# A change to a kernel

A Trainium2 kernel in Tile. Each change is traced through the code before it is run; then its result is given, and at the end why.

## The inputs

From the reference program:

~~~python
D_MODEL = 1024
BATCH = 1
SEQ = 2048
DEPTH = 1
DEC_BATCH = 8
DEC_SEQ = 1
PAST_LEN = 16384
PAGE_SIZE = 128
H_A = 4
DK = D_MODEL // 8
DV = D_MODEL // 8
QK_DIM = H_A * DK
V_DIM = H_A * DV
QKV_DIM = 2 * QK_DIM + V_DIM
CONV_A = 4
DELTA_CHUNK = 64
H_B = 4
D_B = D_MODEL // 8
SGU_DIM = H_B * D_B
SGU_CHUNK = 128
OFF_Z = QKV_DIM
OFF_BETA = OFF_Z + V_DIM
OFF_ALPHA = OFF_BETA + H_A
OFF_U = OFF_ALPHA + H_A
OFF_VB = OFF_U + SGU_DIM
IN_DIM = OFF_VB + SGU_DIM
MIX_DIM = V_DIM + SGU_DIM
D_FF = ((8 * D_MODEL // 3 + 127) // 128) * 128
CONV_F = 3
N_MOD = 6
EPS = 1e-6
kernel_name = "hymba_gdn_chunkmlp_convffn_adaln_step"
_first_inputs = setup_inputs
_narrow_inputs = setup_inputs
~~~

The reference program's inputs, by name, type and shape:

~~~text
x_prompt: float32 [1, 2048, 1024]
x_sample: float32 [8, 1, 1024]
state_delta: float32 [1, 8, 4, 128, 128]
state_qkv_conv: float32 [1, 8, 3, 1536]
state_ffn_conv: float32 [1, 8, 2, 5632]
c_prompt: float32 [1, 1024]
c_sample: float32 [8, 1024]
w_mod: float32 [1, 1024, 6144]
b_mod: float32 [1, 6144]
norm1: float32 [1, 1024]
w_in: float32 [1, 1024, 3080]
conv_qkv: float32 [1, 4, 1536]
a_log: float32 [1, 4]
dt_bias: float32 [1, 4]
gdn_norm: float32 [1, 128]
sgu_norm: float32 [1, 4, 128]
w_sgu: float32 [1, 4, 128, 128]
b_sgu: float32 [1, 4, 128]
w_out: float32 [1, 1024, 1024]
norm2: float32 [1, 1024]
w_up: float32 [1, 1024, 5632]
conv_ffn_w: float32 [1, 3, 5632]
conv_ffn_b: float32 [1, 5632]
w_down: float32 [1, 2816, 1024]
final_norm: float32 [1024]
~~~

## The kernel

This version passes the check below. Parts that the changes do not touch are left out, as marked.

~~~python
from contextlib import ExitStack
from itertools import chain
import numpy as np
import concourse.bass as bass
import concourse.tile as tile
from concourse import mybir
F32 = mybir.dt.float32
F32R = mybir.dt.float32r
BF16 = mybir.dt.bfloat16
AF = mybir.ActivationFunctionType
ALU = mybir.AluOpType
PSUM = bass.MemoryType.PSUM
DRAM = bass.MemoryType.DRAM
D = 1024
KT = 8
NS = 8
T = 2048
COLS = NS + T
NSEG = 4
SEG = 512
DFF = 2816
FT = 22
EPS = 1e-6
BIG = 1e30
HW = NS + T // 2
VEC = {}
_o = 0
for _n, _w in (("norm1", 8), ("norm2", 8), ("final", 8), ("b_mod", 48), ("cqkv", 48),
               ("cffn", 132), ("cffb", 44), ("gdn", 1), ("sgun", 4)):
    VEC[_n] = (_o, _w)
    _o += _w
NVEC = _o
NROW = 4 + 4 + 512 + 4
def trunk(ctx, tc, A, O):
    nc = tc.nc
    V, S_, G, PE = nc.vector, nc.scalar, nc.gpsimd, nc.tensor
    def pool(stack, name, bufs=1, **kw):
        return stack.enter_context(tc.tile_pool(name=name, bufs=bufs, **kw))
    con = pool(ctx, "con")
    dr = pool(ctx, "dr", space=DRAM)
    pg = pool(ctx, "pg", bufs=3, space=PSUM)
# ... lines 42 to 44 left out
    def psg():
        return pg.tile([128, 512], F32, tag="g", name="g")
    def pst():
        return pt.tile([128, 512], F32, tag="t", name="t")
    def psc():
        return pc.tile([128, 512], F32, tag="c", name="c")
    ident = con.tile([128, 128], F32, name="ident")
    upper = con.tile([128, 128], F32, name="upper")
    ones = con.tile([128, 128], F32, name="ones")
    vec = con.tile([128, NVEC], F32, name="vec")
    mod = con.tile([128, 48, 9], F32, name="mod")
    s1 = con.tile([128, 8, 9], F32, name="s1")
    s2 = con.tile([128, 8, 9], F32, name="s2")
    epst = con.tile([128, 1], F32, name="epst")
    halo = con.tile([128, 12, 3], F32, name="halo")
    halof = con.tile([128, 44, 2], F32, name="halof")
    nc.scalar.dma_start(out=vec, in_=A["vec"])
    nc.scalar.dma_start(out=ident, in_=A["ident"])
    nc.scalar.dma_start(out=upper, in_=A["upper"])
    V.memset(ones, 1.0)
    V.memset(epst, EPS)
    G.memset(halo, 0.0)
    G.memset(halof, 0.0)
    def vc(name, i=0, n=1):
        o, _ = VEC[name]
        return vec[:, o + i:o + i + n]
    x1d = [[dr.tile([128, HW], F32, name=f"x1d{i}_{k}") for k in range(KT)] for i in range(2)]
    h2d = [[dr.tile([128, HW], F32, name=f"h2d{i}_{k}") for k in range(KT)] for i in range(2)]
    def sub_lo(out, a, hi, eng=None):
        (eng or V).tensor_tensor(out=out, in0=a, in1=hi.bitcast(F32), op=ALU.subtract)
    def split(out_h, out_l, a, eng=None):
        S_.activation(out=out_h, in_=a, func=AF.Copy)
        sub_lo(out_l, a, out_h, eng)
    def blocks(W):
        n = -(-W // 512)
        return [(i * (W // n), W // n) for i in range(n)]
    def gemm_steps(ps, w, mov, c0, n, order=None):
        ks = order or range(len(mov))
        for k in ks:
            wh, wl = w[k]
            mh, ml = mov[k]
            PE.matmul(ps[:, :n], wh, mh[:, c0:c0 + n], start=k == ks[0], stop=False)
            PE.matmul(ps[:, :n], wh, ml[:, c0:c0 + n], start=False, stop=False)
            PE.matmul(ps[:, :n], wl, mh[:, c0:c0 + n], start=False, stop=k == ks[-1])
            yield 3 * n / 2400
    def run(steps):
        for _ in steps:
            pass
    def gemm(*a):
        run(gemm_steps(*a))
    def weave(main, side):
        now = ready = 0.0
        with tc.manual_schedule(engines={mybir.EngineType.PE}):
            for dt in main:
                now += dt
                while side and ready <= now:
                    step = next(side, None)
                    if step is None:
                        side = None
                    else:
                        now += step[0]
                        ready = now + step[1]
            if side:
                run(side)
    wp = pool(ctx, "wp")
    v4 = lambda a: a.rearrange("p (t i) -> p t i", t=4)
    def wslab(src):
        raw = wp.tile([128, 1024], F32, tag="wr", name="wr", bufs=2)
        nc.sync.dma_start(out=raw, in_=src)
        return raw
    def weight(src, p=wp, t=""):
        raw = wslab(src)
        wh = p.tile([128, 1024], F32R, tag="wh" + t, name="wh", bufs=2)
        wl = p.tile([128, 1024], F32R, tag="wl" + t, name="wl", bufs=2)
        split(wh, wl, raw)
        return [(wh[:, k * 128:(k + 1) * 128], wl[:, k * 128:(k + 1) * 128]) for k in range(KT)]
    def rstd_of(out, ps, n, width):
        S_.activation(out=out[:, :n], in_=ps[:, :n], func=AF.Sqrt, scale=1.0 / width,
                      bias=epst[0:out.shape[0], 0:1])
        V.reciprocal(out=out[:, :n], in_=out[:, :n])
    def token_rstd(pl, bank, acc, n, c):
        m = n // c
        ps = bank()
        for i in range(m):
            PE.matmul(ps[0:c, i:i + 1], acc[:, i * c:i * c + c], ones[:, 0:1], start=True, stop=True)
        r = pl.tile([128, 4], F32, tag="rtok", name="rtok", bufs=2)
        rstd_of(r[0:c], ps[0:c], m, D)
        ps = bank()
        for i in range(m):
            PE.matmul(ps[:, i * c:i * c + c], r[0:c, i:i + 1].to_broadcast([c, 128]), ident[0:c, 0:c],
                      start=True, stop=True)
        return ps
    st1 = ExitStack()
    stp = ExitStack()
    p1 = pool(stp, "p1", side="right", reuse_waits="tile")
    hp = pool(st1, "hp", bufs=8, reuse_waits="tile")
    pa = pool(st1, "pa", reuse_waits="tile")
    mp = pool(st1, "mp", bufs=8, reuse_waits="tile")
    def small(shape, tag, bufs=2):
        return p1.tile(list(shape), F32, tag=tag, name=tag, bufs=bufs)
    def nm():
        return p1.tile([128, 520], F32, tag="nm", name="nm", bufs=3)
    def cv():
        return p1.tile([128, 520], F32, tag="cv", name="cv", bufs=4)
    def lt():
        return pa.tile([128, 512], F32, tag="lt", name="lt", bufs=3)
    def sv(shape=(128, 1024)):
        return pa.tile(list(shape), F32, tag="sv", name="sv", bufs=3)
    def uvt():
        return p1.tile([128, 2, 520], F32, tag="uv", name="uv", bufs=2)
    def big(pl, tag, shape=(128, 16, 128)):
        return pl.tile(list(shape), F32, tag=tag, name=tag)
    wsT = p1.tile([128, 4, 128], F32, name="wsT")
    rows = p1.tile([128, NROW], F32, name="rows")
    maskneg = p1.tile([128, 128], F32, name="maskneg")
    nega = p1.tile([128, 4], F32, name="nega")
    wbah = p1.tile([128, 240], F32R, name="wbah")
    cact = p1.tile([128, 8, 32], F32, name="cact")
    raws = p1.tile([128, 12, 8], F32, name="raws")
    zs = p1.tile([128, 4, 8], F32, name="zs")
    us = p1.tile([128, 4, 8], F32, name="us")
    gvs = p1.tile([128, 4, 8], F32, name="gvs")
    dt_b, alog, bsg = rows[:, 0:4], rows[:, 4:8], rows[:, 8:520].rearrange("p (h i) -> p h i", h=4)
    w00 = rows[:, 520:524]
    nd = dr.tile([4, 16, 32, 32], F32, name="nd")
    td = dr.tile([4, 16, 32, 32], F32, name="td")
    def mod_group(b, slabs):
        ps = pm.tile([128, 512], F32, tag="m", name="m")
        for n in range(16):
            i2, k = divmod(n, KT)
            i = 0
            while i < 4:
                wm = next(slabs)
                w = min(wm.shape[1], 1024 - i * 256)
                c = b * 2048 + i2 * 1024 + i * 256
                nc.sync.dma_start(out=wm[:, 0:w], in_=A["w_mod"][k * 128:(k + 1) * 128, c:c + w])
                for j in range(w // 256):
                    PE.matmul(ps[32 * i:32 * i + 32, i2 * 256:i2 * 256 + 256], cact[:, k, :],
                              wm[:, j * 256:(j + 1) * 256], start=k == 0, stop=k == KT - 1,
                              tile_position=(0, 32 * i))
                    i += 1
            yield
        m = nm()
        S_.activation(out=m[:, 0:512], in_=ps, func=AF.Copy)
        tp = pst()
        for j in range(4):
            PE.transpose(tp[:, j * 128:(j + 1) * 128], m[:, j * 128:(j + 1) * 128], ident)
        for j in range(4):
            f0 = b * 16 + (j // 2) * 8 + j % 2
            V.tensor_tensor(out=mod[:, f0:f0 + 7:2, :],
                            in0=tp[:, j * 128:(j + 1) * 128].rearrange("p (i c) -> p i c", i=4)[:, :, 0:9],
                            in1=vc("b_mod", f0, 7)[:, 0:7:2].unsqueeze(2).to_broadcast([128, 4, 9]), op=ALU.add)
        yield
    def mp_slabs():
        while True:
            for tag in ("mh", "ml"):
                yield mp.tile([128, 520], F32, tag=tag, name="slab")[:, 0:512]
    def scale_of(out, sc, nrm):
        V.scalar_tensor_tensor(out=out, in0=mod[:, sc:sc + 8, :], scalar=1.0,
                               in1=vc(nrm, 0, 8).unsqueeze(2).to_broadcast([128, 8, 9]),
                               op0=ALU.add, op1=ALU.mult)
    def load_x(s):
        c0 = 0 if s == 0 else NS + SEG * s
        W = SEG + (NS if s == 0 else 0)
        x = []
        for k in range(0, KT, 2):
            t = pa.tile([128, 2, 520], F32, tag="kqx", name="x", bufs=4)
            nc.sync.dma_start(out=t[:, :, :W], in_=A["xT"][k * 128:(k + 2) * 128, c0:c0 + W].rearrange(
                "(k p) w -> p k w", p=128))
            x += [t[:, 0], t[:, 1]]
        return c0, W, x
    def norm_sum(x, W):
        acc = nm()
        for k in range(KT):
            if k == 0:
                S_.activation(out=acc[:, :W], in_=x[k][:, :W], func=AF.Square)
            else:
                sq = nm()
                S_.activation(out=sq[:, :W], in_=x[k][:, :W], func=AF.Square)
                G.tensor_tensor(out=acc[:, :W], in0=acc[:, :W], in1=sq[:, :W], op=ALU.add)
        rstd = nm()
        for c0, n in blocks(W):
            ps = token_rstd(p1, psc, acc[:, c0:c0 + n], n, 65 if n == 260 else 128)
            S_.activation(out=rstd[:, c0:c0 + n], in_=ps[:, :n], func=AF.Copy)
        return rstd
    def qkv_tile(ft, h, W, out=None):
        w = weight(A["w_in"][ft])
        off = W - SEG
        cr = cv()
        V.tensor_copy(out=cr[:, 0:3], in_=halo[:, ft, :])
        acc = cv()
        for c0, n in blocks(W):
            ps = psg()
            gemm(ps, w, h, c0, n)
            o = off if c0 == 0 else 0
            if o:
                V.tensor_copy(out=raws[:, ft, :], in_=ps[:, 0:o])
            d0 = c0 + o - off
            S_.activation(out=cr[:, 3 + d0:3 + d0 + n - o], in_=ps[:, o:n], func=AF.Copy)
            S_.activation(out=acc[:, d0:d0 + n - o], in_=ps[:, o:n], func=AF.Copy, scale=vc("cqkv", ft * 4 + 3))
        V.tensor_copy(out=halo[:, ft, :], in_=cr[:, SEG:SEG + 3])
        acc = acc[:, 0:SEG]
        for j in (2, 1, 0):
            V.scalar_tensor_tensor(out=acc, in0=cr[:, j:j + SEG], scalar=vc("cqkv", ft * 4 + j),
                                   in1=acc, op0=ALU.mult, op1=ALU.add)
        acc = v4(acc)
        out = acc if out is None else out
        S_.activation(out=out, in_=acc, func=AF.Silu)
        return out
    def ba_tile(s, h, W):
        off = W - SEG
        nt = 5 if s == 0 else 4
        raw = nm()
        for b0, n in blocks(W):
            ps = psg()
            for k in range(KT):
                for i in range(2):
                    PE.matmul(ps[:, :n], wbah[:, k * 16:k * 16 + 128], h[k][i][:, b0:b0 + n],
                              start=k == 0 and i == 0, stop=k == KT - 1 and i == 1)
            S_.activation(out=raw[0:32, b0:b0 + n], in_=ps[0:32, :n], func=AF.Copy)
        ps = pst()
        for t in range(nt):
            c = off + 128 * t if t < 4 else 0
            PE.transpose(ps[:, t * 32:t * 32 + 32], raw[0:32, c:c + 128], ident[0:32, 0:32])
        ba = small((128, 5, 16), "ba")
        V.tensor_copy(out=ba[:, :nt], in_=ps[:, :nt * 32].rearrange("p (t c) -> p t c", c=32)[:, :, 0:16])
        bt = ba.rearrange("p t c -> p c t")[:, :, 0:nt]
        beta, g, x, e = (small((128, 4, 5), n) for n in ("beta", "g", "gx", "ge"))
        N = slice(0, nt)
        bc = lambda a: a.unsqueeze(2).to_broadcast([128, 4, nt])
        V.tensor_tensor(out=beta[:, :, N], in0=bt[:, 0:4], in1=bt[:, 8:12], op=ALU.add)
        V.tensor_tensor(out=x[:, :, N], in0=bt[:, 4:8], in1=bt[:, 12:16], op=ALU.add)
        V.tensor_tensor(out=x[:, :, N], in0=x[:, :, N], in1=bc(dt_b), op=ALU.add)
        V.scalar_tensor_tensor(out=e[:, :, N], in0=x[:, :, N], scalar=-1.0, in1=x[:, :, N],
                               op0=ALU.mult, op1=ALU.max)
        S_.activation(out=e[:, :, N], in_=e[:, :, N], func=AF.Exp, scale=-1.0)
        S_.activation(out=beta[:, :, N], in_=beta[:, :, N], func=AF.Exp, scale=-1.0)
        S_.activation(out=e[:, :, N], in_=e[:, :, N], func=AF.Ln, bias=ones[:, 0:1])
        V.scalar_tensor_tensor(out=g[:, :, N], in0=x[:, :, N], scalar=0.0, in1=e[:, :, N],
                               op0=ALU.max, op1=ALU.add)
        V.tensor_tensor(out=g[:, :, N], in0=g[:, :, N], in1=bc(nega), op=ALU.mult)
        V.tensor_scalar(out=beta[:, :, N], in0=beta[:, :, N], scalar1=1.0, scalar2=None, op0=ALU.add)
        V.reciprocal(out=beta[:, :, N], in_=beta[:, :, N])
        ps = psc()
        PE.matmul(ps[:, 0:16], upper, g[:, :, 0:4], start=True, stop=True)
        PE.matmul(ps[:, 16:32], ones, g[:, :, 0:4], start=True, stop=True)
        gc = small((128, 32), "gc")
        V.tensor_copy(out=gc, in_=ps[:, 0:32])
        ed = small((128, 32), "ed")
        V.tensor_tensor(out=ed[:, 0:16], in0=gc[:, 16:32], in1=gc[:, 0:16], op=ALU.subtract)
        V.tensor_copy(out=ed[:, 16:32], in_=gc[:, 16:32])
        S_.activation(out=ed, in_=ed, func=AF.Exp)
        return beta, g, gc, ed
    def square_sum(src, out, tag):
        junk = p1.tile([128, 128], BF16, tag="jk" + tag, name="jk")
        S_.activation(out=junk, in_=src, func=AF.Square, accum_out=out)
    def k_head(hd, Z):
        kq, gc, ed, beta = Z["kq"][hd], Z["gc"], Z["ed"], Z["beta"]
        gb = psc()
        for t in range(4):
            u = hd * 4 + t
            PE.matmul(gb[:, t * 128:(t + 1) * 128], gc[:, u:u + 1].to_broadcast([128, 128]), ident,
                      start=True, stop=True)
        dm = Z["A"][:, hd * 4:hd * 4 + 4, :]
        for t in range(4):
# ... lines 310 to 312 left out
        S_.activation(out=dm, in_=dm, func=AF.Exp)
        S_.activation(out=Z["eg"][:, hd], in_=v4(gb), func=AF.Exp)
# ... lines 315 to 321 left out
        cd = Z["cd"][:, hd * 4:hd * 4 + 4]
        V.tensor_scalar(out=c, in0=sk, scalar1=EPS, scalar2=None, op0=ALU.add)
        V.reciprocal(out=c, in_=c)
        V.tensor_tensor(out=c, in0=c, in1=beta[:, hd, 0:4], op=ALU.mult)
        V.tensor_tensor(out=cd, in0=c, in1=ed[:, hd * 4:hd * 4 + 4], op=ALU.mult)
        for t in range(4):
            S_.activation(out=Z["ktok"][:, t, hd, :], in_=tk[:, t * 128:(t + 1) * 128], func=AF.Copy,
                          scale=cd[:, t:t + 1])
        gr = psc()
        for t in range(4):
            PE.matmul(gr[:, t * 128:(t + 1) * 128], kq[:, t, 0, :], kq[:, t, 0, :], start=True, stop=True)
        for t in range(4):
            V.scalar_tensor_tensor(out=Z["N"][:, hd * 4 + t, :], in0=gr[:, t * 128:(t + 1) * 128],
                                   scalar=c[:, t:t + 1], in1=dm[:, t, :], op0=ALU.mult, op1=ALU.mult)
    def q_head(hd, Z):
# ... lines 337 to 340 left out
        for t in range(4):
            square_sum(tq[:, t * 128:(t + 1) * 128], Z["ssq"][:, 1, hd * 4 + t:hd * 4 + t + 1], "q")
        gr = psc()
        for t in range(4):
            PE.matmul(gr[:, t * 128:(t + 1) * 128], kq[:, t, 0, :], kq[:, t, 1, :], start=True, stop=True)
        for t in range(4):
            u = hd * 4 + t
# ... lines 348 to 352 left out
    def v_head(hd, vf, Z):
        tv = pst()
        for t in range(4):
            PE.transpose(tv[:, t * 128:(t + 1) * 128], vf[:, t, :], ident)
        for t in range(4):
            S_.activation(out=Z["vtok"][:, t, hd, :], in_=tv[:, t * 128:(t + 1) * 128], func=AF.Copy,
                          scale=Z["rt"][:, hd * 4 + t:hd * 4 + t + 1])
    def solve_load(Z):
        for b in range(4):
            nc.scalar.dma_start(out=nd[b].rearrange("u j i -> j u i"),
                                in_=Z["N"][32 * b:32 * b + 32, :, 32 * b:32 * b + 32])
        NB, TB = sv((64, 32, 32)), sv((64, 32, 32))
        nc.scalar.dma_start(out=NB, in_=nd.rearrange("b u j i -> (b u) j i"))
        G.memset(TB, 0.0)
        G.memset(TB.rearrange("p i c -> p (i c)")[:, 0:1024:33], 1.0)
        Z["NB"], Z["TB"], Z["TP"] = NB, TB, pa.tile([64, 256], F32, tag="TP", name="TP")
    def solve_steps(Z, js):
        NB, TB, TP = Z["NB"], Z["TB"], Z["TP"]
        for j in js:
            r, w = 31 - j, j + 1
            tmp = TP[:, 0:r * w].rearrange("p (i c) -> p i c", i=r)
            V.tensor_tensor(out=tmp, in0=NB[:, j, j + 1:32].unsqueeze(2).to_broadcast([64, r, w]),
                            in1=TB[:, j:j + 1, 0:w].to_broadcast([64, r, w]), op=ALU.mult)
            V.tensor_tensor(out=TB[:, j + 1:32, 0:w], in0=TB[:, j + 1:32, 0:w], in1=tmp, op=ALU.subtract)
    def solve_merge(Z):
        N, TT = Z["N"], Z["TT"]
        u32 = lambda a: a.rearrange("p (u c) -> p u c", u=16)
        nc.scalar.dma_start(out=td.rearrange("b u i c -> (b u) i c"), in_=Z["TB"])
        Tn = lt()
# ... lines 382 to 384 left out
        V.transpose(out=tr, in_=Tn)
# ... lines 386 to 388 left out
        TA = sv((128, 16, 64))
        V.memset(TA[0:32, :, 32:64], 0.0)
        for b in range(2):
            V.tensor_copy(out=TA[32 * b:32 * b + 32, :, 32 * b:32 * b + 32], in_=Tn[32 * b:32 * b + 32])
        px = psc()
        for u in range(16):
            for b1 in (0, 2):
                r1, r2 = 32 * b1, 32 * b1 + 32
                PE.matmul(px[r2:r2 + 32, u * 32:u * 32 + 32], N[r1:r1 + 32, u, r2:r2 + 32], Tn[r1:r1 + 32, u, :],
                          start=True, stop=True, tile_position=(r1, r2))
        Xs = u32(lt())
        for b1 in (0, 2):
            r2 = 32 * b1 + 32
            V.tensor_copy(out=Xs[r2:r2 + 32], in_=u32(px)[r2:r2 + 32])
        py = psc()
        for u in range(16):
            for b1 in (0, 2):
                r1, r2 = 32 * b1, 32 * b1 + 32
                PE.matmul(py[r1:r1 + 32, u * 32:u * 32 + 32], Xs[r2:r2 + 32, u, :], TT[r2:r2 + 32, u, r2:r2 + 32],
                          start=True, stop=True, tile_position=(r2, r1))
            PE.matmul(py[32:64, u * 32:u * 32 + 32], TT[32:64, u, 32:64], Xs[32:64, u, :],
                      start=True, stop=True, tile_position=(32, 32))
        for b1 in (0, 2):
            r1, r2 = 32 * b1, 32 * b1 + 32
            V.tensor_scalar(out=TT[r1:r1 + 32, :, r2:r2 + 32], in0=u32(py)[r1:r1 + 32],
                            scalar1=-1.0, scalar2=None, op0=ALU.mult)
        V.tensor_scalar(out=TA[32:64, :, 0:32], in0=u32(py)[32:64], scalar1=-1.0, scalar2=None, op0=ALU.mult)
        X2 = sv((128, 16, 64))
        u64 = lambda a: a.rearrange("p (u c) -> p u c", u=8)
        for hf in range(2):
            px = psc()
            for u in range(8):
                v = hf * 8 + u
                PE.matmul(px[64:128, u * 64:u * 64 + 64], N[0:64, v, 64:128], TA[0:64, v, :],
                          start=True, stop=True, tile_position=(0, 64))
            V.tensor_copy(out=X2[64:128, hf * 8:hf * 8 + 8], in_=u64(px)[64:128])
            py = psc()
            for u in range(8):
                v = hf * 8 + u
                PE.matmul(py[0:64, u * 64:u * 64 + 64], X2[64:128, v, :], TT[64:128, v, 64:128],
                          start=True, stop=True, tile_position=(64, 0))
            V.tensor_scalar(out=TT[0:64, hf * 8:hf * 8 + 8, 64:128], in0=u64(py)[0:64],
                            scalar1=-1.0, scalar2=None, op0=ALU.mult)
    def scan(Z):
        kq, ed, so = Z["kq"], Z["ed"], Z["so"]
        hs = [slice(h * 128, (h + 1) * 128) for h in range(4)]
        for t in range(4):
            S = Z["S"]
# ... lines 437 to 452 left out
            S2 = pa.tile([128, 512], F32, tag="S", name="S", bufs=2)
# ... lines 454 to 467 left out
        q2 = small((128, 16), "q2")
        V.tensor_scalar(out=q2, in0=Z["ssq"][:, 1, :], scalar1=EPS, scalar2=128.0 * EPS, op0=ALU.add, op1=ALU.mult)
        f = small((128, 16), "f")
        V.scalar_tensor_tensor(out=f, in0=Z["so"], scalar=1.0 / 128, in1=q2, op0=ALU.mult, op1=ALU.add)
        S_.activation(out=f, in_=f, func=AF.Sqrt)
        V.reciprocal(out=f, in_=f)
# ... lines 474 to 478 left out
    def gdn_post(Z, z, W, mix):
        off = W - SEG
        o = Z["vtok"]
        for h in range(4):
            tp = pst()
            for t in range(4):
                PE.transpose(tp[:, t * 128:(t + 1) * 128], o[:, t, h, :], ident)
            V.scalar_tensor_tensor(out=z[:, h, :], in0=tp, scalar=vc("gdn"), in1=z[:, h, :],
                                   op0=ALU.mult, op1=ALU.mult)
            mh, ml = mix[h]
            split(mh[:, off:W], ml[:, off:W], z[:, h, :])
    def act_steps(i, hx, W, func, out, smp):
        w = weight(A["w_in"][i])
        off = W - SEG
        for c0, n in blocks(W):
            ps = psg()
            yield from gemm_steps(ps, w, hx, c0, n)
            o = off if c0 == 0 else 0
            if o:
                S_.activation(out=smp, in_=ps[:, 0:o], func=func)
            d0 = c0 + o - off
            S_.activation(out=out[:, d0:d0 + n - o], in_=ps[:, o:n], func=func)
    def act_tile(*a):
        run(act_steps(*a))
# ... lines 503 to 514 left out
        S_.activation(out=ss, in_=ss, func=AF.Sqrt, scale=1.0 / 128, bias=epst[:, 0:1])
        V.reciprocal(out=ss, in_=ss)
# ... lines 517 to 519 left out
        ps = pst()
        for t in range(4):
            PE.matmul(ps[:, t * 128:(t + 1) * 128], v[:, t * 128:(t + 1) * 128], wsT[:, h, :], start=True, stop=True)
        V.scalar_tensor_tensor(out=v4(v), in0=v4(ps), scalar=vc("sgun", h),
                               in1=bsg[:, h:h + 1, :].to_broadcast([128, 4, 128]), op0=ALU.mult, op1=ALU.add)
        G.tensor_tensor(out=v, in0=v, in1=u, op=ALU.mult)
        mh, ml = mix[4 + h]
# ... lines 527 to 529 left out
        for ft in fts:
# ... lines 531 to 544 left out
    def modulate(x, W, rstd, sc, sh0):
        off = W - SEG
        for k in range(KT):
            h = x[k]
            G.tensor_tensor(out=h[:, :W], in0=h[:, :W], in1=rstd[:, :W], op=ALU.mult)
            V.tensor_scalar(out=h[:, off:W], in0=h[:, off:W], scalar1=sc[:, k, 0:1],
                            scalar2=mod[:, sh0 + k, 0:1], op0=ALU.mult, op1=ALU.add)
            if off:
                V.tensor_tensor(out=h[:, :off], in0=h[:, :off], in1=sc[:, k, 1:9], op=ALU.mult)
                V.tensor_tensor(out=h[:, :off], in0=h[:, :off], in1=mod[:, sh0 + k, 1:9], op=ALU.add)
            yield k, h
    def norm_h(x, W, rstd):
        out = []
        for k, h in modulate(x, W, rstd, s1, 0):
            hh = hp.tile([128, 520], F32R, tag="hh", name="hh")
            hl = hp.tile([128, 520], F32R, tag="hl", name="hl")
            split(hh[:, :W], hl[:, :W], h[:, :W])
            out.append((hh, hl))
        return out
    def norm_h2(x, c0, W):
        rstd = norm_sum(x, W)
        for k, h in modulate(x, W, rstd, s2, 24):
            nc.sync.dma_start(out=h2d[c0 // HW][k][:, c0 % HW:c0 % HW + W], in_=h[:, :W])
    sbuf = {}
    def sblk(n, w):
        if n not in sbuf:
            if not sbuf:
                sbuf["tile"], sbuf["next"] = sv(), 0
            sbuf[n] = sbuf["tile"][:, sbuf["next"]:sbuf["next"] + w]
            sbuf["next"] += w
        return sbuf[n]
    def s48(n):
        return sblk(n, 32).rearrange("p (h s) -> p h s", h=4)
# ... lines 578 to 582 left out
        V.tensor_copy(out=nq[:, :, 0:2, :], in_=stq[:, :, 1:3, :])
        V.tensor_copy(out=nq[:, :, 2, :], in_=raws)
# ... lines 585 to 590 left out
        V.tensor_tensor(out=skf, in0=raws, in1=bw(3), op=ALU.mult)
# ... lines 592 to 594 left out
        S_.activation(out=skf, in_=skf, func=AF.Silu)
        return sk
    def load_state(b):
        s0 = nm()[:, 0:512].rearrange("p (h v) -> p h v", h=4)
        nc.sync.dma_start(out=s0, in_=A["st_delta"][b].rearrange("h k v -> k h v"))
        return s0
    def smp_delta(sk, beta, g):
        pr = sblk("pr", 96).rearrange("p (c h s) -> p c h s", c=3, h=4)
        V.tensor_tensor(out=pr[:, 0:2], in0=sk[:, 0:2], in1=sk[:, 0:2], op=ALU.mult)
        V.tensor_tensor(out=pr[:, 2], in0=sk[:, 0], in1=sk[:, 1], op=ALU.mult)
        ps = pst()
        PE.matmul(ps[:, 0:96], ones, pr.rearrange("p c h s -> p (c h s)"), start=True, stop=True)
        rqk = pr[:, 0:2]
        S_.activation(out=rqk.rearrange("p c h s -> p (c h s)"), in_=ps[:, 0:64], func=AF.Sqrt, bias=epst[:, 0:1])
        qk = s48("qk")
        V.tensor_copy(out=flat(qk), in_=ps[:, 64:96])
        V.reciprocal(out=rqk, in_=rqk)
        V.tensor_scalar(out=rqk[:, 0], in0=rqk[:, 0], scalar1=128.0 ** -0.5, scalar2=None, op0=ALU.mult)
        V.tensor_tensor(out=sk[:, 0:2], in0=sk[:, 0:2], in1=rqk, op=ALU.mult)
        V.tensor_tensor(out=qk, in0=qk, in1=rqk[:, 0], op=ALU.mult)
        V.tensor_tensor(out=qk, in0=qk, in1=rqk[:, 1], op=ALU.mult)
        ps = pst()
# ... lines 617 to 622 left out
        V.tensor_copy(out=flat(bb), in_=ps[:, 0:32])
        S_.activation(out=flat(eg), in_=ps[:, 32:64], func=AF.Exp)
        pq = pst()
        pv = pq[:, 0:64].rearrange("p (h s c) -> p c h s", h=4, s=8)
        for b in range(NS):
            s0 = load_state(b)
            for h in range(4):
                c = (h * 8 + b) * 2
                PE.matmul(pq[:, c:c + 2], s0[:, h, :], sk[:, 0:2, h, b], start=True, stop=True)
        vn, o = s48("vn"), s48("os")
        V.tensor_tensor(out=vn, in0=pv[:, 1], in1=eg, op=ALU.mult)
        V.tensor_tensor(out=vn, in0=sk[:, 2], in1=vn, op=ALU.subtract)
        V.tensor_tensor(out=vn, in0=vn, in1=bb, op=ALU.mult)
        V.tensor_tensor(out=o, in0=pv[:, 0], in1=eg, op=ALU.mult)
        V.tensor_tensor(out=qk, in0=qk, in1=vn, op=ALU.mult)
        V.tensor_tensor(out=o, in0=o, in1=qk, op=ALU.add)
        return vn, o, eg
    def smp_gate(o):
        qk = s48("qk")
        V.tensor_tensor(out=qk, in0=o, in1=o, op=ALU.mult)
        ps = pst()
        PE.matmul(ps[:, 0:32], ones, flat(qk), start=True, stop=True)
        rs = s48("rs")
        rstd_of(flat(rs), ps, 32, 128)
        V.tensor_tensor(out=o, in0=o, in1=rs, op=ALU.mult)
        V.scalar_tensor_tensor(out=o, in0=o, scalar=vc("gdn"), in1=zs, op0=ALU.mult, op1=ALU.mult)
        return o
    def smp_state(sk, vn, eg):
# ... lines 651 to 654 left out
        V.tensor_copy(out=kv, in_=tp[0:32, 0:256].rearrange("p (c i) -> p c i", c=2))
        for b in range(NS):
# ... lines 657 to 660 left out
            ps = pst()
            PE.matmul(ps, kv[:, 0, :], vm.rearrange("p h i -> p (h i)"), start=True, stop=True)
            for h in range(4):
                V.scalar_tensor_tensor(out=s0[:, h, :], in0=s0[:, h, :], scalar=eg[:, h, b:b + 1],
                                       in1=ps[:, h * 128:(h + 1) * 128], op0=ALU.mult, op1=ALU.add)
            nc.sync.dma_start(out=O["nd_s"][b].rearrange("h k v -> k h v"), in_=s0)
    def smp_sgu():
        sq = s48("ssq_s")
        V.tensor_tensor(out=sq, in0=gvs, in1=gvs, op=ALU.mult)
        ps = pst()
        PE.matmul(ps[:, 0:32], ones, flat(sq), start=True, stop=True)
        rs = s48("rs_s")
        rstd_of(flat(rs), ps, 32, 128)
        V.tensor_tensor(out=gvs, in0=gvs, in1=rs, op=ALU.mult)
        V.tensor_tensor(out=gvs, in0=gvs, in1=vc("sgun", 0, 4).unsqueeze(2).to_broadcast([128, 4, 8]), op=ALU.mult)
        nc.scalar.dma_start(out=O["sgu_v"], in_=gvs)
        o = sq
        V.tensor_tensor(out=o, in0=gvs, in1=w00.unsqueeze(2).to_broadcast([128, 4, 8]), op=ALU.mult)
        V.tensor_tensor(out=o, in0=o, in1=bsg[:, :, 0:1].to_broadcast([128, 4, 8]), op=ALU.add)
        V.tensor_tensor(out=o, in0=o, in1=us, op=ALU.mult)
        return o
    def smp_mix(mix, k0, o):
        for k in range(4):
            mh, ml = mix[k0 + k]
            V.tensor_copy(out=mh[:, 0:NS], in_=o[:, k, :])
            sub_lo(ml[:, 0:NS], o[:, k, :], mh[:, 0:NS])
    c = nm()[:, 0:72].rearrange("p (k c) -> p k c", k=8)
    nc.scalar.dma_start(out=c, in_=A["cT"])
    V.memset(cact, 0.0)
    S_.activation(out=cact[:, :, 0:9], in_=c, func=AF.Silu)
# ... lines 691 to 694 left out
    wbav = wbah[:, 0:128].rearrange("p (k c) -> p k c", k=8)
    S_.activation(out=wbav[:, :, 0:8], in_=wba, func=AF.Copy)
    sub_lo(wbav[:, :, 8:16], wba, wbav[:, :, 0:8])
    c0, W, x = load_x(0)
    rstd = norm_sum(x, W)
    first = [wp.tile([128, 1024], F32, tag="wr", name="wr", bufs=2) for _ in range(2)]
    first += [sv() for _ in range(3)]
    first += [uvt().rearrange("p a b -> p (a b)")[:, 0:1024]]
    for pl, tag in ((pa, "nz"), (pa, "ve"), (p1, "TT"), (pa, "A"), (pa, "ktok")):
        t = pl.tile([128, 2, 1024], F32, tag=tag, name=tag)
        first += [t[:, 0], t[:, 1]]
    for _ in mod_group(0, iter(first)):
        pass
    nc.scalar.dma_start(out=wsT, in_=A["wsT"])
    G.tensor_tensor(out=wsT, in0=wsT, in1=upper.unsqueeze(1).to_broadcast([128, 4, 128]), op=ALU.mult)
    V.tensor_scalar(out=maskneg, in0=upper, scalar1=-1.0, scalar2=BIG, op0=ALU.add, op1=ALU.mult)
    S_.activation(out=nega, in_=alog, func=AF.Exp)
    V.tensor_scalar(out=nega, in0=nega, scalar1=-1.0, scalar2=None, op0=ALU.mult)
    scale_of(s1, 8, "norm1")
    S0 = pa.tile([128, 512], F32, tag="S", name="S", bufs=2)
    V.memset(S0, 0.0)
    def begin(s, h, W, extra=iter(())):
        Z = {}
# ... lines 718 to 725 left out
        Z["kq"] = [pa.tile([128, 4, 2, 128], F32, tag="kqx", name="kq", bufs=4) for _ in range(4)]
        for hd in range(4):
            qkv_tile(4 + hd, h, W, Z["kq"][hd][:, :, 0, :])
            k_head(hd, Z)
            for _ in range(2):
                next(extra, None)
        S_.activation(out=Z["rt"], in_=Z["ssq"][:, 0, :], func=AF.Sqrt, bias=epst[:, 0:1])
        solve_load(Z)
        return Z
# ... lines 735 to 737 left out
    Z = begin(0, h, W, extra)
    for s in range(NSEG):
        Z["S"] = state
        Z["TT"] = big(p1, "TT")
        G.memset(Z["TT"], 0.0)
        for hd in range(4):
# ... lines 744 to 746 left out
            for _ in range(4):
                next(extra, None)
        solve_merge(Z)
        Z["vtok"] = big(pa, "ve", (128, 4, 4, 128))
        for hd in range(4):
            v_head(hd, qkv_tile(8 + hd, h, W), Z)
            for _ in range(4):
                next(extra, None)
        for _ in extra:
            pass
        if s == 0:
            sk = smp_conv()
            vn, o_s, eg_s = smp_delta(sk, Z["beta"], Z["g"])
        mix = [(mp.tile([128, 520], F32R, tag="mh", name="mh"), mp.tile([128, 520], F32R, tag="ml", name="ml"))
               for _ in range(KT)]
        for hd in range(4):
            sgu(hd, h, W, mix)
# ... lines 764 to 773 left out
        if s == NSEG - 1:
            nc.scalar.dma_start(out=O["nd_p"].rearrange("h k v -> k h v"),
                                in_=state.rearrange("p (h v) -> p h v", h=4))
            nc.scalar.dma_start(out=O["nqkv_p"], in_=halo)
        last = (c0, W, mix)
        if s + 1 < NSEG:
            c0, W, x = load_x(s + 1)
            h = norm_h(x, W, norm_sum(x, W))
        xa = big(p1, "TT", (128, 4, 520))
        x1 = [xa[:, k] for k in range(4)]
        for _ in range(2):
            t = uvt()
            x1 += [t[:, 0], t[:, 1]]
        out_proj(range(4), *last, x1)
        if s + 1 < NSEG:
            Z = begin(s + 1, h, W)
        if s == 0:
            smp_state(sk, vn, eg_s)
        out_proj(range(4, KT), *last, x1)
        if s + 1 < NSEG:
            norm_h2(x1, *last[:2])
    st1.close()
    st2 = ExitStack()
    hp2 = pool(st2, "hp2", bufs=8, reuse_waits="tile")
    q1 = pool(st2, "q1", reuse_waits="tile")
    rot = [0]
    def psd():
        rot[0] += 1
        pl, tag = ((pc, "c"), (pt, "t"), (pm, "m"))[rot[0] * 2 % 5 // 2]
        return pl.tile([128, 512], F32, tag=tag, name="d")
    def load_h2(c0, W):
        out = []
        for k in range(KT):
            raw = q1.tile([128, HW], F32, tag="acc", name="stage", bufs=4)
            nc.sync.dma_start(out=raw[:, :W], in_=h2d[c0 // HW][k][:, :W])
            hh = hp2.tile([128, HW], F32R, tag="hh", name="hh")
            hl = hp2.tile([128, HW], F32R, tag="hl", name="hl")
            split(hh[:, :W], hl[:, :W], raw[:, :W])
            out.append((hh, hl))
        return out
    def up(ft, h2, W):
        off = W - 1024
        w = weight(A["w_up"][ft])
        raw = q1.tile([128, 2 + 1024], F32, tag="raw", name="raw", bufs=3)
        V.tensor_copy(out=raw[:, 0:2], in_=halof[:, ft, :])
        acc = q1.tile([128, HW], F32, tag="acc", name="acc", bufs=4)
        for b0, n in blocks(W):
            ps = psg()
            gemm(ps, w, h2, b0, n)
            o = off if b0 == 0 else 0
            if o:
                V.tensor_copy(out=nfs[:, ft, 1, :], in_=ps[:, 0:o])
                V.scalar_tensor_tensor(out=acc[:, 0:o], in0=ps[:, 0:o], scalar=vc("cffn", ft * 3 + 2),
                                       in1=pref[:, ft, :], op0=ALU.mult, op1=ALU.add)
            d0 = b0 + o - off
            S_.activation(out=raw[:, 2 + d0:2 + d0 + n - o], in_=ps[:, o:n], func=AF.Copy)
            S_.activation(out=acc[:, b0 + o:b0 + n], in_=ps[:, o:n], func=AF.Identity,
                          scale=vc("cffn", ft * 3 + 2), bias=vc("cffb", ft))
        V.tensor_copy(out=halof[:, ft, :], in_=raw[:, 1024:1026])
        for j in (1, 0):
            V.scalar_tensor_tensor(out=acc[:, off:W], in0=raw[:, j:j + 1024], scalar=vc("cffn", ft * 3 + j),
                                   in1=acc[:, off:W], op0=ALU.mult, op1=ALU.add)
        return acc
    def pair(i, h2, W):
        a = up(i, h2, W)
        S_.activation(out=a[:, :W], in_=a[:, :W], func=AF.Silu)
        b = up(FT + i, h2, W)
        V.tensor_tensor(out=a[:, :W], in0=a[:, :W], in1=b[:, :W], op=ALU.mult)
        mh = q1.tile([128, HW], F32R, tag="midh", name="midh", bufs=3)
        ml = q1.tile([128, HW], F32R, tag="midl", name="midl", bufs=3)
        split(mh[:, :W], ml[:, :W], a[:, :W])
        return mh, ml
    def down(i0, mids, W, xa, blks=None, after=None):
        off = W - 1024
        w = [weight(A["w_down"][i0 + j], q2, "d") for j in range(len(mids))]
        for b0, n in blks or blocks(W):
            for ft in range(KT):
                ps = psd()
                gemm(ps, [w[j][ft] for j in range(len(mids))], mids, b0, n)
                o = off if b0 == 0 else 0
                if o:
                    smp = q2.tile([128, 8], F32, tag="smp", name="smp", bufs=2)
                    V.tensor_tensor(out=smp, in0=ps[:, 0:o], in1=mod[:, 40 + ft, 1:9], op=ALU.mult)
                    V.tensor_tensor(out=xa[ft][:, 0:o], in0=xa[ft][:, 0:o], in1=smp, op=ALU.add)
                V.scalar_tensor_tensor(out=xa[ft][:, b0 + o:b0 + n], in0=ps[:, o:n], scalar=mod[:, 40 + ft, 0:1],
                                       in1=xa[ft][:, b0 + o:b0 + n], op0=ALU.mult, op1=ALU.add)
            if after:
                after(b0, n)
    def final(c0, b0, n, xa, fast=False):
        acc = q2.tile([128, 512], F32, tag="sq", name="sacc", bufs=3)
        for k in range(KT):
            if k == 0:
                S_.activation(out=acc[:, :n], in_=xa[k][:, b0:b0 + n], func=AF.Square)
            else:
                sq = q2.tile([128, 512], F32, tag="sq", name="sq", bufs=3)
                S_.activation(out=sq[:, :n], in_=xa[k][:, b0:b0 + n], func=AF.Square)
                (V if fast else G).tensor_tensor(out=acc[:, :n], in0=acc[:, :n], in1=sq[:, :n], op=ALU.add)
        r = token_rstd(q2, psd, acc, n, n // 4 if n % 128 else 128)
        for k in range(KT):
            V.scalar_tensor_tensor(out=xa[k][:, b0:b0 + n], in0=xa[k][:, b0:b0 + n], scalar=vc("final", k),
                                   in1=r[:, :n], op0=ALU.mult, op1=ALU.mult)
            nc.sync.dma_start(out=O["yT"][k * 128:(k + 1) * 128, c0 + b0:c0 + b0 + n], in_=xa[k][:, b0:b0 + n])
    h2 = load_h2(0, HW)
    norm_h2(x1, *last[:2])
    stp.close()
    q2 = pool(st2, "q2", side="right", reuse_waits="tile")
    stf = q2.tile([128, 44, 2, 8], F32, name="stf")
    pref = q2.tile([128, 44, 8], F32, name="pref")
    nfs = q2.tile([128, 44, 2, 8], F32, name="nfs")
    nc.scalar.dma_start(out=stf, in_=A["st_ffn"])
    wf = vc("cffn", 0, 132).rearrange("p (f j) -> p f j", j=3)
    tmf = q2.tile([128, 512], F32, tag="sq", name="tmf", bufs=3)[:, 0:352].rearrange("p (f s) -> p f s", f=44)
    V.tensor_tensor(out=pref, in0=stf[:, :, 0, :], in1=wf[:, :, 0:1].to_broadcast([128, 44, 8]), op=ALU.mult)
    V.tensor_tensor(out=tmf, in0=stf[:, :, 1, :], in1=wf[:, :, 1:2].to_broadcast([128, 44, 8]), op=ALU.mult)
    V.tensor_tensor(out=pref, in0=pref, in1=tmf, op=ALU.add)
    V.tensor_tensor(out=pref, in0=pref, in1=vc("cffb", 0, 44).unsqueeze(2).to_broadcast([128, 44, 8]), op=ALU.add)
    V.tensor_copy(out=nfs[:, :, 0, :], in_=stf[:, :, 1, :])
    done = None
    for hf in range(2):
        c0, W = (0, HW) if hf == 0 else (HW, 1024)
        h2 = load_h2(c0, W) if hf else h2
        pend = None
        for c in range(FT // 2):
            m0 = pair(2 * c, h2, W)
            if c == 0:
                for b in blocks(HW) if hf else ():
                    final(0, *b, done)
                xa = []
                for k in range(KT):
                    x = q2.tile([128, HW], F32, tag="xa", name="xa", bufs=8)
                    nc.sync.dma_start(out=x[:, :W], in_=x1d[c0 // HW][k][:, :W])
                    xa.append(x)
            if pend:
                down(*pend, W, xa)
            m1 = pair(2 * c + 1, h2, W)
            pend = (2 * c, [m0, m1])
        if hf == 0:
            down(*pend, W, xa)
            done = xa
    down(*pend, W, xa, [(0, 512), (512, 256), (768, 256)], lambda b0, n: final(c0, b0, n, xa, n < 512))
    nc.scalar.dma_start(out=O["nffn_p"], in_=halof)
    nc.scalar.dma_start(out=O["nffn_s"], in_=nfs)
    st2.close()
def _layout(i):
    f = lambda n: np.asarray(i[n])
    fm = lambda v, n: v.reshape(n, 128, -1).transpose(1, 0, 2).reshape(128, -1)
    x = np.concatenate([f("x_sample")[:, 0], f("x_prompt")[0]], 0)
    c = np.concatenate([f("c_prompt"), f("c_sample")], 0)
    w_in = f("w_in")[0]
    cols = np.concatenate([w_in[:, 0:2048], w_in[:, 2056:3080]], 1)
    tiles = lambda w: w.reshape(8, 128, -1, 128).transpose(2, 1, 0, 3).reshape(-1, 128, 1024)
    vec = np.concatenate([
        fm(f("norm1")[0], 8), fm(f("norm2")[0], 8), fm(f("final_norm"), 8), fm(f("b_mod")[0], 48),
        fm(f("conv_qkv")[0].T, 12), fm(f("conv_ffn_w")[0].T, 44), fm(f("conv_ffn_b")[0], 44),
        f("gdn_norm")[0][:, None], f("sgu_norm")[0].T], 1)
    w_sgu = f("w_sgu")[0]
    b_sgu = f("b_sgu")[0]
    rows = np.concatenate([f("dt_bias")[0], f("a_log")[0], b_sgu.reshape(-1), w_sgu[:, 0, 0]])
    st_q = f("state_qkv_conv")[0].transpose(2, 1, 0).reshape(12, 128, 3, 8).transpose(1, 0, 2, 3)
    st_f = f("state_ffn_conv")[0].transpose(2, 1, 0).reshape(44, 128, 2, 8).transpose(1, 0, 2, 3)
    return {
        "xT": x.T, "cT": c.T.reshape(8, 128, 9).transpose(1, 0, 2), "w_mod": f("w_mod")[0],
        "w_in": tiles(cols), "w_ba": w_in[:, 2048:2056].reshape(8, 128, 8).transpose(1, 0, 2),
        "w_out": tiles(f("w_out")[0]), "w_up": tiles(f("w_up")[0]),
        "w_down": f("w_down")[0].reshape(22, 128, 1024),
        "vec": vec, "rows": rows, "wsT": w_sgu.transpose(2, 0, 1),
        "st_qkv": st_q, "st_ffn": st_f, "st_delta": f("state_delta")[0],
        "ident": np.eye(128, dtype=np.float32), "upper": np.triu(np.ones((128, 128), np.float32)),
    }
_OUTS = {
    "yT": (D, COLS), "nd_p": (4, 128, 128), "nd_s": (8, 4, 128, 128), "nqkv_p": (128, 12, 3),
    "nqkv_s": (128, 12, 3, 8), "nffn_p": (128, 44, 2), "nffn_s": (128, 44, 2, 8), "sgu_v": (128, 4, 8),
}
def _unpack(r):
    y = r["yT"].T
    q_p = r["nqkv_p"].transpose(2, 1, 0).reshape(1, 1, 3, 1536)
    f_p = r["nffn_p"].transpose(2, 1, 0).reshape(1, 1, 2, 5632)
    q_s = r["nqkv_s"].transpose(3, 2, 1, 0).reshape(1, 8, 3, 1536)
    f_s = r["nffn_s"].transpose(3, 2, 1, 0).reshape(1, 8, 2, 5632)
    sv = r["sgu_v"].transpose(2, 1, 0).reshape(1, 8, 1, 4, 128)
    c = np.ascontiguousarray
    return (c(y[NS:])[None], c(y[:NS])[:, None], r["nd_p"][None, None], r["nd_s"][None],
            c(q_p), c(q_s), c(f_p), c(f_s), c(sv))
def build(nc, arrays):
    A = {n: nc.dram_tensor(f"in_{n}", a.shape, F32, kind="ExternalInput").ap() for n, a in arrays.items()}
    O = {n: nc.dram_tensor(f"out_{n}", s, F32, kind="ExternalOutput").ap() for n, s in _OUTS.items()}
    with tile.TileContext(nc, schedule_with_timeline_sim=True) as tc:
        with ExitStack() as ctx:
            trunk(ctx, tc, A, O)
def kernel(**inputs):
    import concourse.bacc as bacc
    from concourse.bass_utils import run_bass_kernel_spmd
    arrays = {n: np.ascontiguousarray(a) for n, a in _layout(inputs).items()}
    nc = bacc.Bacc("TRN2", target_bir_lowering=False, num_devices=1)
    build(nc, arrays)
    r = run_bass_kernel_spmd(nc, [{f"in_{n}": a for n, a in arrays.items()}], core_ids=[0])
    return _unpack({n: np.asarray(r.results[0][f"out_{n}"]).reshape(s) for n, s in _OUTS.items()})
~~~

## The check

Each version is built for the chip and then run in the instruction-level simulator with its race detector on. The run must end, and the outputs must be finite and agree with the reference within bounds. A version can fail by a data race, a semaphore race, a deadlock, NaN or inf, wrong values, a read of memory that it has not written, or a refusal by the build. The simulator fills memory that was never written with NaN and refuses most reads of bytes that still belong to an earlier tile. Tile gives a tile its slot at its first write; tiles of one tag take their slots in the order in which the code first writes them, while other ready work may be reordered; a deadlock over slots is found when the kernel is built.

## Change 1, to the kernel above

~~~diff
--- before.py
+++ after.py
@@ -122,13 +122,22 @@
         S_.activation(out=out[:, :n], in_=ps[:, :n], func=AF.Sqrt, scale=1.0 / width,
                       bias=epst[0:out.shape[0], 0:1])
         V.reciprocal(out=out[:, :n], in_=out[:, :n])
-    def token_rstd(pl, bank, acc, n, c):
+    def token_sums(acc, n, c, banks, first=True, last=True):
+        out = []
+        for i in range(n // c):
+            ps = banks[i * len(banks) // (n // c)]
+            out.append(ps[0:c, i:i + 1])
+            PE.matmul(out[i], acc[:, i * c:i * c + c], ones[:, 0:1], start=first, stop=last)
+        return out if len(banks) > 1 else [ps[0:c, 0:n // c]]
+    def token_rstd(pl, bank, sums, n, c):
         m = n // c
-        ps = bank()
-        for i in range(m):
-            PE.matmul(ps[0:c, i:i + 1], acc[:, i * c:i * c + c], ones[:, 0:1], start=True, stop=True)
         r = pl.tile([128, 4], F32, tag="rtok", name="rtok", bufs=2)
-        rstd_of(r[0:c], ps[0:c], m, D)
+        i = 0
+        for ps in sums:
+            w = ps.shape[1]
+            S_.activation(out=r[0:c, i:i + w], in_=ps, func=AF.Sqrt, scale=1.0 / D, bias=epst[0:c, 0:1])
+            i += w
+        V.reciprocal(out=r[0:c, 0:m], in_=r[0:c, 0:m])
         ps = bank()
         for i in range(m):
             PE.matmul(ps[:, i * c:i * c + c], r[0:c, i:i + 1].to_broadcast([c, 128]), ident[0:c, 0:c],
@@ -224,7 +233,8 @@
                 G.tensor_tensor(out=acc[:, :W], in0=acc[:, :W], in1=sq[:, :W], op=ALU.add)
         rstd = nm()
         for c0, n in blocks(W):
-            ps = token_rstd(p1, psc, acc[:, c0:c0 + n], n, 65 if n == 260 else 128)
+            c = 65 if n == 260 else 128
+            ps = token_rstd(p1, psc, token_sums(acc[:, c0:c0 + n], n, c, [psc()]), n, c)
             S_.activation(out=rstd[:, c0:c0 + n], in_=ps[:, :n], func=AF.Copy)
         return rstd
     def qkv_tile(ft, h, W, out=None):
@@ -834,14 +844,16 @@
             V.scalar_tensor_tensor(out=acc[:, off:W], in0=raw[:, j:j + 1024], scalar=vc("cffn", ft * 3 + j),
                                    in1=acc[:, off:W], op0=ALU.mult, op1=ALU.add)
         return acc
-    def pair(i, h2, W):
+    def pair(i, h2, W, parts=1):
         a = up(i, h2, W)
         S_.activation(out=a[:, :W], in_=a[:, :W], func=AF.Silu)
         b = up(FT + i, h2, W)
-        V.tensor_tensor(out=a[:, :W], in0=a[:, :W], in1=b[:, :W], op=ALU.mult)
         mh = q1.tile([128, HW], F32R, tag="midh", name="midh", bufs=3)
         ml = q1.tile([128, HW], F32R, tag="midl", name="midl", bufs=3)
-        split(mh[:, :W], ml[:, :W], a[:, :W])
+        for j in range(parts):
+            c = slice(W // parts * j, W // parts * (j + 1))
+            V.tensor_tensor(out=a[:, c], in0=a[:, c], in1=b[:, c], op=ALU.mult)
+            split(mh[:, c], ml[:, c], a[:, c])
         return mh, ml
     def down(i0, mids, W, xa, blks=None, after=None):
         off = W - 1024
@@ -857,22 +869,39 @@
                     V.tensor_tensor(out=xa[ft][:, 0:o], in0=xa[ft][:, 0:o], in1=smp, op=ALU.add)
                 V.scalar_tensor_tensor(out=xa[ft][:, b0 + o:b0 + n], in0=ps[:, o:n], scalar=mod[:, 40 + ft, 0:1],
                                        in1=xa[ft][:, b0 + o:b0 + n], op0=ALU.mult, op1=ALU.add)
-            if after:
-                after(b0, n)
-    def final(c0, b0, n, xa, fast=False):
+                if after:
+                    after(b0, n, ft)
+    def final_sum(b0, n, xa, eng):
+        c = n // 4 if n % 128 else 128
         acc = q2.tile([128, 512], F32, tag="sq", name="sacc", bufs=3)
+        banks = [psg(), psg()] if eng is PE else None
         for k in range(KT):
-            if k == 0:
-                S_.activation(out=acc[:, :n], in_=xa[k][:, b0:b0 + n], func=AF.Square)
+            sq = acc if k == 0 else q1.tile([128, 2 + 1024], F32, tag="raw", name="sq", bufs=3)[:, 0:512]
+            S_.activation(out=sq[:, :n], in_=xa[k][:, b0:b0 + n], func=AF.Square)
+            if eng is PE:
+                ps = token_sums(sq, n, c, banks, k == 0, k == KT - 1)
+            elif k:
+                eng.tensor_tensor(out=acc[:, :n], in0=acc[:, :n], in1=sq[:, :n], op=ALU.add)
+            if k < KT - 1:
+                yield
+        if eng is not PE:
+            ps = token_sums(acc, n, c, [psd()])
+        yield token_rstd(q2, psd, ps, n, c), acc
+    def final_out(c0, b0, n, xa, sums, eng):
+        for step in sums:
+            pass
+        r, acc = step
+        if eng is G:
+            S_.activation(out=acc[:, :n], in_=r[:, :n], func=AF.Copy)
+        for k in range(KT):
+            x = xa[k][:, b0:b0 + n]
+            if eng is G:
+                S_.activation(out=x, in_=x, func=AF.Copy, scale=vc("final", k))
+                G.tensor_tensor(out=x, in0=x, in1=acc[:, :n], op=ALU.mult)
             else:
-                sq = q2.tile([128, 512], F32, tag="sq", name="sq", bufs=3)
-                S_.activation(out=sq[:, :n], in_=xa[k][:, b0:b0 + n], func=AF.Square)
-                (V if fast else G).tensor_tensor(out=acc[:, :n], in0=acc[:, :n], in1=sq[:, :n], op=ALU.add)
-        r = token_rstd(q2, psd, acc, n, n // 4 if n % 128 else 128)
-        for k in range(KT):
-            V.scalar_tensor_tensor(out=xa[k][:, b0:b0 + n], in0=xa[k][:, b0:b0 + n], scalar=vc("final", k),
-                                   in1=r[:, :n], op0=ALU.mult, op1=ALU.mult)
-            nc.sync.dma_start(out=O["yT"][k * 128:(k + 1) * 128, c0 + b0:c0 + b0 + n], in_=xa[k][:, b0:b0 + n])
+                V.scalar_tensor_tensor(out=x, in0=x, scalar=vc("final", k), in1=r[:, :n], op0=ALU.mult, op1=ALU.mult)
+            (nc.scalar if n == 256 else nc.sync).dma_start(
+                out=O["yT"][k * 128:(k + 1) * 128, c0 + b0:c0 + b0 + n], in_=x)
     h2 = load_h2(0, HW)
     norm_h2(x1, *last[:2])
     stp.close()
@@ -897,7 +926,7 @@
             m0 = pair(2 * c, h2, W)
             if c == 0:
                 for b in blocks(HW) if hf else ():
-                    final(0, *b, done)
+                    final_out(0, *b, done, final_sum(*b, done, G), V)
                 xa = []
                 for k in range(KT):
                     x = q2.tile([128, HW], F32, tag="xa", name="xa", bufs=8)
@@ -905,12 +934,24 @@
                     xa.append(x)
             if pend:
                 down(*pend, W, xa)
-            m1 = pair(2 * c + 1, h2, W)
+            m1 = pair(2 * c + 1, h2, W, 2 if hf and 2 * c + 2 == FT else 1)
             pend = (2 * c, [m0, m1])
         if hf == 0:
             down(*pend, W, xa)
             done = xa
-    down(*pend, W, xa, [(0, 512), (512, 256), (768, 256)], lambda b0, n: final(c0, b0, n, xa, n < 512))
+    sums = {}
+    def finish(b0, n, ft):
+        if ft == 0:
+            sums[b0] = final_sum(b0, n, xa, PE if b0 else G)
+        if ft < KT - 1:
+            next(sums[b0])
+        elif b0:
+            sums[b0] = list(sums[b0])
+            if b0 == 512:
+                final_out(c0, 0, 512, xa, sums[0], G)
+    down(*pend, W, xa, [(0, 512), (512, 256), (768, 256)], finish)
+    for b0 in (512, 768):
+        final_out(c0, b0, 256, xa, sums[b0], V)
     nc.scalar.dma_start(out=O["nffn_p"], in_=halof)
     nc.scalar.dma_start(out=O["nffn_s"], in_=nfs)
     st2.close()
~~~

### Trace

1. The diff, hunk by hunk.
 - `token_sums`/`token_rstd`: the per-token sums become their own function taking a bank list; square root runs once per returned slice, then one reciprocal on `r[0:c, 0:m]`.
 - `norm_sum`: passes `token_sums(..., [psc()])`.
 - `pair`: optional `parts`, multiplying and splitting in column slices.
 - `down`: `after(b0, n, ft)` moves inside the `ft` loop.
 - `final` becomes the generator `final_sum` and `final_out`; squares move from q2 tag `sq` to q1 tag `raw`; two `psg()` banks for the PE form.
 - Tail: `finish`, dict `sums`, and `final_out` for 512 and 768 after the last `down`. DMA for n == 256 goes on `nc.scalar`.

2. `token_sums` with one bank. `norm_sum` at s = 0: W = 520, blocks give (0,260),(260,260), c = 65, four matmuls into columns 0..3 of one bank, each `start=first, stop=last` with both True. `banks[i * 1 // 4]` is 0 for every i. The return is `[ps[0:65, 0:4]]`, so w = 4 and one Sqrt fills `r[0:65, 0:4]`. At W = 512: c = 128, four columns. All columns that the reciprocal touches are written. `psc()` is still taken twice in the same order. Closed.

3. `token_sums` with two banks: n = 256, so `n % 128` is 0 and c = 128. i = 0 picks `banks[0]`, column 0; i = 1 picks `banks[1]`, column 1. Could the second column's start clear the first's written-bits? The Trainium skill's PSUM page says that a start clears the written-bits of the whole 2 KiB bank over the written quadrants, and that two groups open at once in the same bank and quadrant cannot both start, or the first loses its partial sum. Here each group has its own bank, which closes it. k = 0 has start, k = 1..6 neither, k = 7 stop; eight matmuls per bank. Two slices of shape [128,1] return; two Sqrts write `r[:,0:1]` and `r[:,1:2]`. Column 0 of bank two is never read.

4. Generator stepping. Block 512, ft = 0: `final_sum(...)` is built, then `next` runs k = 0 on `xa[0]`, just updated by this `down`, and yields. ft = 3: k = 3 on `xa[3]`. ft = 6: k = 6, seventh yield. ft = 7: `list(sums[b0])` runs k = 7 on the updated `xa[7]`, no yield there, then yields `(r, acc)`, a one-entry list. Block 0: ft 0..6 run k = 0..6; ft = 7 does nothing as `b0` is 0; `final_out(c0, 0, 512, xa, sums[0], G)` later resumes at k = 7. Does any square precede its update? No; k equals ft or trails it. In `final_out`, `for step in sums` ends with the tuple; None yields are overwritten.

5. Block 0 through G: `acc` holds the sum at k = 0..7 via `G.tensor_tensor` on SBUF tiles. `token_sums(acc, ...)` reads it, then `S_.activation(out=acc[:, :n], in_=r[:, :n], Copy)` overwrites it; the dependency on the same tile orders the two. `G.tensor_tensor(out=x, in0=x, in1=acc)` touches SBUF only, which satisfies the rule that GpSimd cannot reach PSUM. The product x·final·r equals the old formula. `scale=vc("final", k)` is a [128,1] operand, legal for ScalarE.

6. The first half's finals at hf = 1, c = 0: blocks(1032) gives three of 344, c = 86, m = 4, eng G for sums, V for output. V reads `r` from PSUM as its only PSUM tensor input. Legal.

7. Tags. `sq` has 3 slots: the tail needs three `acc` tiles at most together. `raw` has 3 slots and shape [128,1026]; each square is freed after one add or two matmuls. `g` has 3 slots: block 512 takes two, block 768 takes two; the second of the latter must wait for the Sqrts of block 512, which depend on nothing of 768. `rtok` is freed once its broadcast matmuls run. No cycle among these.

8. `psd` rotation, where a held tile may matter. Calls before the last `down`: hf = 0 has 11 downs × 24 = 264; hf = 1 has 6 + 10 × 16 = 166; total 430, a multiple of 5. In the last `down`, numbers 1..8 are block 0 and 9..16 block 512. Number 17 is the block-512 `r`: 34 % 5 // 2 = 2, tag `m`. Numbers 18, 19 serve block 0 (`c`, `t`). Block 768 is 20..27, and 22 gives 44 % 5 // 2 = 2, tag `m` again. The pool lines are left out; eight banks less three for `g`, and the 2:2:1 pattern, suggest a single `m` slot.

9. Does number 22 then wait for ever? Its slot frees after the readers of number 17, the V operations of `final_out(c0, 512, 256, ...)`, which stand later in the code. Those need `r`, `vec` and `xa[k][:, 512:768]`. Block 768 writes `xa[k][:, 768:1024]`, a disjoint range, so by bytes no reader of 17 needs number 22, and ready work may be placed ahead. Only a dependency taken over the whole `xa` tile would close a cycle: the reader on `xa[2]` would follow the block-768 update. The printed lines address disjoint ranges, so the cycle does not follow from them, but this is the tightest point.

10. `pair` with parts = 2: W = 1024, slices 0:512 and 512:1024 cover `mh`, `ml` and `a` fully; other calls use one slice of W. Both halves are written before `down` reads them. Space: no new tag or shape is added, and the old `sq` use only shrinks.

11. DMA: outputs of 256 columns go on the scalar queue, disjoint ranges of `yT`, each after its `x` write through tile tracking. Columns 1032 + 512 and + 768 with width 256 reach 2056 = COLS. `x` is not reused after. Closed.

12. Weighing: arithmetic, ordering and operands hold in every changed place. The riskiest access is the block-512 `r` kept in tag `m` across block 768; it closes because its readers use only columns 512:768. A slot deadlock is the leading alternative, with the forecast being a pass.

Verdict before the run: it passes the check (chance of passing: 77 in 100).

### Result

The version passed the check.

## Why change 1 passed

A near version deadlocked:

~~~text
DeadlockException: Deadlock detected!
Tile g_22576 (needed by I-22579, InstMatmult from kernel.py::130) is waiting for a slot of tag 'g' (without tag= or offset=, a tile's tag is its name) of pool 'pg' (bufs=3); all of that tag's slots are held by g_22440, g_22441, g_22575.
Tile sq_22624 (needed by I-22625, InstActivation from kernel.py::880) is waiting for a slot of tag 'raw' of pool 'q1' (bufs=3); all of that tag's slots are held by sq_22588, sq_22600, sq_22612.
If the tiles on a line above must be live at the same time, raise bufs= for their tag or give some of them another tag.
  line 1007, in kernel: build(nc, arrays)
[cut]
~~~

From that version to this one:

~~~diff
--- before.py
+++ after.py
@@ -889,7 +889,7 @@
         yield token_rstd(q2, psd, ps, n, c), acc
     def final_out(c0, b0, n, xa, sums, eng):
-        for s in sums:
+        for step in sums:
             pass
-        r, acc = s
+        r, acc = step
         if eng is G:
             S_.activation(out=acc[:, :n], in_=r[:, :n], func=AF.Copy)
@@ -946,6 +946,8 @@
         if ft < KT - 1:
             next(sums[b0])
-        elif b0 == 512:
-            final_out(c0, 0, 512, xa, sums[0], G)
+        elif b0:
+            sums[b0] = list(sums[b0])
+            if b0 == 512:
+                final_out(c0, 0, 512, xa, sums[0], G)
     down(*pend, W, xa, [(0, 512), (512, 256), (768, 256)], finish)
     for b0 in (512, 768):
~~~

The weakest place is the handover from block 512 to block 768 in `finish`. Each calls `banks = [psg(), psg()]`, four tiles on tag `g`, which has 3 slots. At `ft` 7 of block 512, `sums[b0] = list(sums[b0])` drains the generator: the k = 7 square, its stopping matmuls and the Sqrts reading both banks are all written before block 768 asks for banks. Both slots can then be freed.

The near version had only `elif b0 == 512: final_out(c0, 0, 512, xa, sums[0], G)`. Block 512's k = 7 step then stood in the later `final_out`, after all of block 768's squares for k = 1 to 6. Its message fits: `g_22440` and `g_22441` are likely block 512's banks, `g_22575` block 768's first, and `g_22576` the one refused. `sq_22588`, `sq_22600` and `sq_22612` (likely k = 1, 2, 3) fill tag `raw` because their matmuls need `g_22576`, so `sq_22624` waits. Block 512's last square comes behind it in that tag and cannot free the banks.

The deciding rule, slots granted in code order of first write within a tag, is the stated build behaviour; the message shows the held slots. The rename to `step` changes nothing.

On a chip. No chip run of this version is shown, and a pass in the simulator leaves that open.

The trace in hindsight. The forecast was right. Step 4 (`list` runs k = 7) and step 7 (slots of `g`) decided it. Step 7's reason, the Sqrts "depend on nothing of 768", is true but insufficient: the near version has the same data independence and deadlocked through the order of tag `raw`. The trace never joined the two steps.

False: step 5, "`acc` holds the sum at k = 0..7 via `G.tensor_tensor`": ScalarE writes `acc` at k = 0 and G adds at k = 1..7, seven adds.

Step 8's counts hold (264 + 166 = 430; numbers 17 and 22 both on `m`). Its single `m` slot is a guess on left-out lines; the pass settles the doubt of step 9 that this tag closes a cycle.

To carry over. When a generator holding pool tiles is stepped inside a loop, it and the next generator together need more slots of a tag than the tag has, and its last step itself needs a slot of another tag that the next generator's steps also use (here `raw`), check that its last step is written before the next generator claims its slots; data independence alone does not then free them, since slots within that other tag go in code order.
